# A change to a kernel

A Trainium2 kernel in raw Bass. Each change is traced through the code before it is run; then its result is given, and at the end why.

## The inputs

From the reference program:

~~~python
D_MODEL = 1024
BATCH = 1
SEQ = 512
DEPTH = 2
GRID_W = 64
CTX_LEN = 256
MLA_HEADS = 8
MLA_NOPE = 64
MLA_ROPE = 32
MLA_QK = MLA_NOPE + MLA_ROPE
MLA_V = 64
MLA_Q_RANK = 768
MLA_KV_RANK = 256
MLA_WIDTH = MLA_HEADS * MLA_V
MLA_SCALE = 1.0 / math.sqrt(MLA_QK)
NA_HEADS = 4
NA_HEAD_DIM = 64
NA_WIDTH = NA_HEADS * NA_HEAD_DIM
NA_WIN_R = 8
NA_WIN_C = 16
NA_SCALE = 1.0 / math.sqrt(NA_HEAD_DIM)
POOL_WINDOWS = (2, 4, 8, 16)
POOL_GROUPS = 4
POOL_GROUP_DIM = 64
POOL_WIDTH = POOL_GROUPS * POOL_GROUP_DIM
MIX_WIDTH = MLA_WIDTH + NA_WIDTH + POOL_WIDTH
IN_COLS = MLA_Q_RANK + MLA_KV_RANK + MLA_ROPE + 3 * NA_WIDTH + POOL_WIDTH
D_FF = 2816
N_MOD = 9
ROPE_BASE = 10000.0
Q_BLOCK = 128
EPS = 1e-6
kernel_name = "hybrid_mla_natten_pool_macaron_dit"
_drawn_inputs = setup_inputs
def setup_inputs(seed: int = 0) -> dict:
    key = jax.random.key(seed)
    ks = jax.random.split(key, 24)
    f32 = jnp.float32
    L = DEPTH
    def nrm(k, shape, s):
        return jax.random.normal(k, shape, f32) * s
    return {
        "x": nrm(ks[0], (BATCH, SEQ, D_MODEL), 1.0),
        "c": nrm(ks[1], (BATCH, D_MODEL), 1.0),
        "ctx": nrm(ks[2], (BATCH, CTX_LEN, D_MODEL), 1.0),
        "c_ctx": nrm(ks[3], (D_MODEL,), 1.0),
        "w_mod": nrm(ks[4], (L, D_MODEL, N_MOD * D_MODEL), 0.5 * D_MODEL ** -0.5),
        "b_mod": nrm(ks[5], (L, N_MOD * D_MODEL), 0.02),
        "w_ffn_gate": nrm(ks[6], (L, 2, D_MODEL, D_FF), D_MODEL ** -0.5),
        "w_ffn_up": nrm(ks[7], (L, 2, D_MODEL, D_FF), D_MODEL ** -0.5),
        "w_ffn_down": nrm(ks[8], (L, 2, D_FF, D_MODEL), D_FF ** -0.5),
        "w_in": nrm(ks[9], (L, D_MODEL, IN_COLS), D_MODEL ** -0.5),
        "g_cq": 1.0 + nrm(ks[10], (L, MLA_Q_RANK), 0.05),
        "w_q_up": nrm(ks[11], (L, MLA_Q_RANK, MLA_HEADS * MLA_QK), MLA_Q_RANK ** -0.5),
        "g_ckv": 1.0 + nrm(ks[12], (L, MLA_KV_RANK), 0.05),
        "w_kv_up": nrm(ks[13], (L, MLA_KV_RANK, MLA_HEADS * (MLA_NOPE + MLA_V)), MLA_KV_RANK ** -0.5),
        "g_mla_q": 1.0 + nrm(ks[14], (L, MLA_QK), 0.05),
        "g_mla_k": 1.0 + nrm(ks[15], (L, MLA_QK), 0.05),
        "g_na_q": 1.0 + nrm(ks[16], (L, NA_HEAD_DIM), 0.05),
        "g_na_k": 1.0 + nrm(ks[17], (L, NA_HEAD_DIM), 0.05),
        "na_rpb": nrm(ks[18], (L, NA_HEADS, 2 * NA_WIN_R - 1, 2 * NA_WIN_C - 1), 0.1),
        "w_pool": nrm(ks[19], (L, POOL_GROUPS, POOL_GROUP_DIM, POOL_GROUP_DIM), POOL_GROUP_DIM ** -0.5),
        "pool_scale": 1.0 + nrm(ks[20], (L, POOL_WIDTH), 0.05),
        "w_out": nrm(ks[21], (L, MIX_WIDTH, D_MODEL), MIX_WIDTH ** -0.5),
    }
def setup_inputs(seed=0):
    import zlib
    import numpy as np
    out = dict(_drawn_inputs(seed))
    spreads = {}
    factors = {'ctx': 3.042,
     'g_cq': 8.0,
     'g_ckv': 8.0,
     'g_mla_q': 8.0,
     'g_mla_k': 8.0,
     'g_na_q': 8.0,
     'g_na_k': 8.0,
     'na_rpb': 25.055,
     'pool_scale': 5.949}
    for name, (base, spread) in spreads.items():
        noise = np.random.default_rng([zlib.crc32(name.encode()), seed]).standard_normal(out[name].shape)
        drawn = base * np.exp(spread * noise) if base else spread * noise
        out[name] = __import__('jax').numpy.asarray(drawn.astype(out[name].dtype))
    for name, factor in factors.items():
        out[name] = (out[name] * factor).astype(out[name].dtype)
    return out
~~~

## The kernel

This version passes the check below. Parts that the changes do not touch are left out, as marked.

~~~python
from contextlib import ExitStack
import numpy as np
import concourse.bass as bass
from concourse import mybir
F32 = mybir.dt.float32
F32R = mybir.dt.float32r
ALU = mybir.AluOpType
ACT = mybir.ActivationFunctionType
AX_X = mybir.AxisListType.X
P = 128
D_MODEL = 1024
KD = D_MODEL // P
SEQ, CTX = 512, 256
# ... lines 14 to 55 left out
def units_of(l):
    tiles = TOK // P
    return [("qn", 0, t) for t in range(q_tiles(l))] + [("kn", 0, t) for t in range(tiles)] + \
        [("vn", 0, t) for t in range(tiles)] + [("q", g, t) for g in range(2) for t in range(q_tiles(l))] + \
        [("k", 0, t) for t in range(tiles)]
UNITS = [units_of(l) for l in range(DEPTH)]
# ... lines 62 to 66 left out
PIECES = [("qn", KD, 2560, NA_WIDTH, c * P, P) for c in range(2)] + [("kn", KD, 0, NA_WIDTH, c * P, P) for c in range(2)] + \
# ... lines 68 to 71 left out
T_P = len(MIX_TILES)
T_WO = T_P + len(PIECES)
PIECE_OF = {"qn": (0, 2, 2560, NA_WIDTH, NA_WIDTH, KD), "kn": (2, 4, 0, NA_WIDTH, NA_WIDTH, KD),
# ... lines 75 to 84 left out
for _l in range(DEPTH):
    for _fi in range(2):
# ... lines 87 to 90 left out
        if _fi == 0:
# ... lines 92 to 94 left out
            WIDTHS += [chunks * m for _, chunks, _, _, _, m in PIECES] + [KD * P] * KD
# ... lines 96 to 133 left out
def last_pair(inst, half):
    return max((v0 + b - 1 for _, b, _, v0 in FF_SEGS[inst][half] if v0 is not None), default=None)
FF_EXTRA = [[19, 31], [None] * 2, [None] * 2, [None] * 2]
def program(nc, x, c, ctx_in, c_ctx, w_mod, w_mod_rows, b_mod, w_gate, w_up, w_down, w_in, g_cq, w_q_up, g_ckv, w_kv_up,
            g_mla_q, g_mla_k, g_na_q, g_na_k, na_rpb, w_pool, pool_scale, w_out,
            k_ident, k_cos, k_sin, k_invcnt, out):
    with ExitStack() as ctx:
# ... lines 141 to 252 left out
        psum2 = ctx.enter_context(nc.psum_tensor("psum2", [P, 1024], F32))
# ... lines 254 to 269 left out
        n_sq, n_acc, n_sum, n_std, n_rstd = (sem(f"n_{k}") for k in ("sq", "acc", "sum", "std", "rstd"))
        n_t, n_hi, n_lo = (sem(f"n_{k}") for k in ("t", "hi", "lo"))
        n_spread, n_whole, n_lo_pool = (sem(f"n_{k}") for k in ("spread", "whole", "lo_pool"))
# ... lines 273 to 301 left out
        def split_hi(eng, t, w, done, raw=w_raw):
            if w == 0:
                return
            if done is not None:
                eng.wait_ge(acc_done, done.n(1))
            eng.wait_ge(w_loaded[t.odd], t.half(1, 16))
            eng.activation(w_hi[:, t.odd, 0:w], raw[:, t.odd, 0:w], ACT.Copy).then_inc(w_hi_done, 1)
        def split_lo(eng, t, w, raw=w_raw):
            if w == 0:
                return
            eng.wait_ge(w_hi_done, t.n(1))
            eng.tensor_tensor(w_lo[:, t.odd, 0:w], raw[:, t.odd, 0:w], w_hi[:, t.odd, 0:w].bitcast(F32),
                              ALU.subtract).then_inc(w_lo_done, 1)
        def read_out(o):
            return o.half(1)
        def product(eng, t, o, chunks, lhs, rhs, cols, at=lambda a: a):
            products(eng, [(t, o, lhs)], chunks, rhs, cols, None, at)
        def products(eng, outs, chunks, rhs, cols, before_chunk=None, at=lambda a: a):
# ... lines 320 to 349 left out
        norms = []
        def norm_parts(q):
            return ((0, SEQ, 0), (SEQ, TOK, 1)) if norms[q]["w"] == TOK else ((0, SEQ // 2, 0), (SEQ // 2, SEQ, 0))
        def squares_at(q):
            return (KD + 2) * q - (2 if q else 0)
        def adds_at(q):
            return squares_at(q) + q
        def sums_at(q):
            return 2 * q
        def chunks_at(q):
            return 2 * KD * q
        def on_pool(i):
            q, p, k = i // (2 * KD), i // KD % 2, i % KD
            return norms[q]["tail"] and k % 2 == 1 and not (norms[q]["late"] and p == 1)
        def pool_chunks(n):
            return sum(1 for i in range(n) if on_pool(i))
        def wait_low(eng, n):
            if n - pool_chunks(n):
                eng.wait_ge(n_lo, n - pool_chunks(n))
            if pool_chunks(n):
                eng.wait_ge(n_lo_pool, pool_chunks(n))
        def norm_square(eng, q, k):
            a0, w = adds_at(q), norms[q]["w"]
            if q:
                wait_low(eng, chunks_at(q))
            if not (a0 == 0 and k.const == 0):
                eng.wait_ge(n_acc, k.n(a0))
            eng.activation(sq[:, k.odd, 0:w], x_chunk(k.n(), w), ACT.Square).then_inc(n_sq, 1)
        def tail_square(eng, q, e, o):
            j, p = e % 2, e // 2
            a, b, _ = norm_parts(q)[p]
            if p:
                eng.wait_ge(acc_free[o.odd], read_out(o))
            else:
                eng.wait_ge(tail_read, 2 * (q - 1) + j + 1)
            eng.wait_ge(n_acc, adds_at(q) + KD - 2 + j)
            eng.activation(sq[:, j, a:b], xT[:, KD - 2 + j, a:b], ACT.Square).then_inc(n_sq, 1)
        def norm_clear(eng, q):
            if q:
                eng.wait_ge(n_sum, sums_at(q))
            eng.memset(acc[:, 0:norms[q]["w"]], 0.0).then_inc(n_acc, 1)
        def norm_add(eng, q, k):
            w = norms[q]["w"]
            eng.wait_ge(n_sq, k.n(squares_at(q) + 1))
            eng.wait_ge(n_acc, k.n(adds_at(q) + 1))
            eng.tensor_tensor(acc[:, 0:w], acc[:, 0:w], sq[:, k.odd, 0:w], ALU.add).then_inc(n_acc, 1)
        def tail_add(eng, q, e):
            a, b, _ = norm_parts(q)[e // 2]
            eng.wait_ge(n_sq, squares_at(q) + KD - 2 + e + 1)
            eng.wait_ge(n_acc, adds_at(q) + KD - 2 + e + 1)
            eng.tensor_tensor(acc[:, a:b], acc[:, a:b], sq[:, e % 2, a:b], ALU.add).then_inc(n_acc, 1)
        def tail_residual(eng, q, e, o):
            j, p = e % 2, e // 2
            a, b, m = norm_parts(q)[p]
            if p:
                eng.wait_ge(acc_done, o.n(1))
            else:
                eng.wait_ge(tail_done, 2 * (q - 1) + j + 1)
            x = xT[:, KD - 2 + j, a:b]
            eng.scalar_tensor_tensor(x, pair[o.odd][:, a:b], mv[:, 2, KD - 2 + j, m:m + 1], x, ALU.mult, ALU.add)\
               .then_inc(acc_free[o.odd] if p else tail_read, 1)
        SUM_AT = TOK
        def norm_tokens(q, p):
            a, b, _ = norm_parts(q)[p]
            return range(a // P, b // P)
        def norm_sum(eng, q, p):
            if q:
                eng.wait_ge(n_std, sums_at(q))
            eng.wait_ge(n_acc, adds_at(q) + (KD - 2 + 2 * (p + 1) if norms[q]["tail"] else KD) + 1)
            for tc in norm_tokens(q, p):
                last = eng.matmul(psum2[:, SUM_AT + tc:SUM_AT + tc + 1], acc[:, tc * P:(tc + 1) * P], ones[:, 0:1],
                                  start=True, stop=True)
            last.then_inc(n_sum, 1)
        def norm_std(eng, q, p):
            t = norm_tokens(q, p)
            eng.wait_ge(n_sum, sums_at(q) + (p + 1 if norms[q]["tail"] else 2))
            eng.activation(nstat[:, 0, t.start:t.stop], psum2[:, SUM_AT + t.start:SUM_AT + t.stop], ACT.Sqrt, bias=eps[:, 0:1],
                           scale=1.0 / D_MODEL).then_inc(n_std, 1)
        def norm_rstd(eng, q, p):
            t = norm_tokens(q, p)
            eng.wait_ge(n_std, sums_at(q) + p + 1)
            eng.reciprocal(nstat[:, 1, t.start:t.stop], nstat[:, 0, t.start:t.stop]).then_inc(n_rstd, 1)
        def norm_spread(eng, q, p):
# ... lines 433 to 438 stand in the diff
        def ring(q, p):
            return 2 if norms[q]["late"] and p == 1 else 4
        def norm_chunk(q, p, k):
            a, b, m = norm_parts(q)[p]
            return nt[:, k % ring(q, p), a:b], a, b, m, chunks_at(q) + KD * p + k
        def norm_scale(eng, q, p, k):
            t, a, b, m, at = norm_chunk(q, p, k)
            if k == 0:
                eng.wait_ge(n_spread, sums_at(q) + p + 1)
                eng.wait_ge(mv_ready, norms[q]["mods"])
                if p == 0:
                    wait_low(eng, chunks_at(q))
            if k >= ring(q, p):
                wait_low(eng, at - ring(q, p) + 1)
            eng.scalar_tensor_tensor(t, xT[:, k, a:b], mv[:, 0, k, m:m + 1], psum2[:, a:b], ALU.mult, ALU.mult)\
               .then_inc(n_t, 1)
        def norm_hi(eng, q, p, k):
            t, a, b, m, at = norm_chunk(q, p, k)
            eng.wait_ge(n_t, at + 1)
            eng.activation(h_hi[:, k, a:b], t, ACT.Identity, bias=mv[:, 1, k, m:m + 1]).then_inc(n_hi, 1)
            if on_pool(at):
                eng.activation(t, t, ACT.Identity, bias=mv[:, 1, k, m:m + 1]).then_inc(n_whole, 1)
        def norm_lo(eng, q, p, k):
            t, a, b, m, at = norm_chunk(q, p, k)
            eng.wait_ge(n_hi, at + 1)
            if on_pool(at):
                return
            eng.scalar_tensor_tensor(h_lo[:, k, a:b], t, mv[:, 1, k, m:m + 1], h_hi[:, k, a:b].bitcast(F32),
                                     ALU.add, ALU.subtract).then_inc(n_lo, 1)
        def norm_lo_pool(eng, q, p, k):
            t, a, b, m, at = norm_chunk(q, p, k)
            eng.wait_ge(n_whole, pool_chunks(at + 1))
            eng.tensor_tensor(h_lo[:, k, a:b], t, h_hi[:, k, a:b].bitcast(F32), ALU.subtract).then_inc(n_lo_pool, 1)
        def part_products(eng, o, chunks, lhs, rhs, a, b, before=None, done=None):
            for k in range(chunks):
                if before:
                    before(k)
                part_product(eng, o, k, lhs, rhs, a, b, k == 0, k == chunks - 1, done)
        def part_product(eng, o, k, lhs, rhs, a, b, first, end, done):
            (wh, wl), (rh, rl), dst = lhs(k), rhs(k, a, b), pair[o.odd][:, a:b]
            eng.matmul(dst, wh, rh, start=first, stop=False)
            eng.matmul(dst, wh, rl, start=False, stop=False)
            last = eng.matmul(dst, wl, rh, start=False, stop=end)
            if end and done is not None:
                last.then_inc(done, 1)
        LAG = 4
        def tail_pe(eng, q, tiles, chunks, rhs):
            def latent_sums(k):
                if k == chunks - 2:
                    norm_sum(eng, q, 0)
            def latent_spread(k):
                if k == 1:
                    norm_spread(eng, q, 0)
            for p, (a, b, _) in enumerate(norm_parts(q)):
                for j, (t, o) in enumerate(tiles):
                    if p == 0:
                        eng.wait_ge(w_lo_done, t.n(1))
                        eng.wait_ge(acc_free[o.odd], o.half())
                    else:
                        eng.wait_ge(tail_read, 2 * (q - 1) + j + 1)
                    before = (latent_sums, latent_spread)[j] if p else None
                    part_products(eng, o, chunks, wtile(t), rhs, a, b, before, acc_done if p else tail_done)
        def third_slot(k):
            return w3_hi[:, k * P:(k + 1) * P], w3_lo[:, k * P:(k + 1) * P]
        def open_pe(eng, q, tiles, cols):
            tail, at = norms[q]["tail"], chunks_at(q)
            lhs = [third_slot if tail and j == 0 else wtile(t) for j, (t, o) in enumerate(tiles)]
            if not tail:
                norm_spread(eng, q, 0)
                norm_spread(eng, q, 1)
                cs_spread_out(eng, 0)
# ... lines 510 to 515 stand in the diff
                        continue
                    if c == 0:
                        eng.wait_ge(w_lo_done, t.n(1))
                        if tail and norms[q]["w"] == TOK:
                            eng.wait_ge(tail_read, 2 * (q - 1) + j + 1)
                        else:
                            eng.wait_ge(acc_free[o.odd], o.half())
# ... lines 523 to 532 stand in the diff
                if not tail and j == 0:
                    cs_spread_out(eng, 1)
        def first_tile_hi(eng, t):
            eng.wait_ge(w_loaded[t.odd], t.half(1, 16))
            eng.activation(w3_hi[:, :], w_raw[:, t.odd, 0:KD * P], ACT.Copy).then_inc(w_hi_done, 1)
        def first_tile_lo(eng, t):
            eng.wait_ge(w_hi_done, t.n(1))
            eng.tensor_tensor(w3_lo[:, :], w_raw[:, t.odd, 0:KD * P], w3_hi[:, :].bitcast(F32), ALU.subtract)\
               .then_inc(w_lo_done, 1)
        def open_act(eng, q, tiles=None, rest=True):
            if tiles:
                (t6, o6), (t7, o7) = tiles
                tail_square(eng, q, 0, o6)
                first_tile_hi(eng, t6 + 2)
                tail_square(eng, q, 1, o7)
                norm_std(eng, q, 0)
                tail_square(eng, q, 2, o6)
            for k in range(KD):
# ... lines 551 to 566 stand in the diff
            if tiles:
                (t6, o6), (t7, o7) = tiles
                tail_residual(eng, q, 0, o6)
                tail_add(eng, q, 0)
                first_tile_lo(eng, t6 + 2)
                tail_residual(eng, q, 1, o7)
                tail_add(eng, q, 1)
                norm_rstd(eng, q, 0)
                tail_residual(eng, q, 2, o6)
            for k in range(0, KD, 2):
                norm_scale(eng, q, 0, k)
# ... lines 578 to 585 stand in the diff
                    split_lo(eng, Nth(1, 1, 0), WIDTHS[1])
                if tiles and k == 0:
                    tail_add(eng, q, 2)
# ... lines 589 to 609 stand in the diff
        def rest_dve(eng, q, n):
            for k in range(2 * n, min(2 * n + 2, KD)):
                norm_scale(eng, q, 1, k)
            for k in range(2 * n, min(2 * n + 2, KD)):
                norm_lo(eng, q, 1, k)
        def x_chunk(k, w):
            return xT[:, k, 0:w] if isinstance(k, int) else xT[:, bass.ds(k, 1), 0:w].rearrange("p a t -> p (a t)")
        X_NORM = {}
        mv_count = 0
        for l in range(DEPTH):
            for b in range(3):
                mv_count += 4
                X_NORM[l, b] = len(norms)
                norms.append(dict(w=SEQ if (l, b) == (DEPTH - 1, 2) else TOK, mods=mv_count, tail=(l, b) != (0, 0),
                                  late=(l, b) == (DEPTH - 1, 1)))
        def mod_ready(eng, tiles):
            eng.wait_ge(mod_started, 1)
            if tiles > START_MOD:
                eng.wait_ge(mod_step, (tiles // 2 - PAIR_0) * PAIR_STEPS)
        def mod_vectors(eng, l, b):
            mod_ready(eng, l * MOD_TILES + (3 * b + 2) * KD)
            for which, group, add in ((0, 3 * b + 1, 1.0), (1, 3 * b, 0.0)):
                u = l * MOD_TILES + group * KD
                for j in range(2):
                    eng.scalar_tensor_tensor(mv[:, which, :, j], mod[:, u:u + KD, j], add,
                                             vecs[:, l, V_BMOD + group * KD:V_BMOD + (group + 1) * KD],
                                             ALU.add, ALU.add).then_inc(mv_ready, 1)
        def gate_vectors(eng, l, b):
            mod_ready(eng, l * MOD_TILES + (3 * b + 3) * KD)
            group, u = 3 * b + 2, l * MOD_TILES + (3 * b + 2) * KD
            bias = vecs if b == 1 else vecs_half
            for j in range(2):
                eng.scalar_tensor_tensor(mv[:, 2, :, j], mod[:, u:u + KD, j], 1.0 if b == 1 else 0.5,
                                         bias[:, l, V_BMOD + group * KD:V_BMOD + (group + 1) * KD],
                                         ALU.mult, ALU.add).then_inc(gate_ready, 1)
            eng.wait_ge(gate_ready, 2 * (3 * l + b + 1))
        def mod_product(eng, n):
            for k in range(KD):
                if k % (KD // 2) == 0:
                    eng.wait_ge(mod_first_loaded[n][2 * k // KD], 16)
                last = eng.matmul(mod_row_ps[n], cs[:, k, :], mod_first[:, k, n * MOD_GROUP * P:(n + 1) * MOD_GROUP * P],
                                  start=k == 0, stop=k == KD - 1)
            last.then_inc(mod_done, 1)
        def mod_turn(eng):
            eng.wait_ge(mod_row_act, START_MOD // MOD_GROUP // 2)
            eng.wait_ge(mod_row_dve, START_MOD // MOD_GROUP // 2)
            for u in range(START_MOD):
                row = mod_rows[0:2, u // MOD_GROUP, u % MOD_GROUP * P:(u % MOD_GROUP + 1) * P]
                last = eng.transpose(pmid[:, 2 * u:2 * u + 2], row, ident[0:2, 0:2])
            last.then_inc(mod_turned, 1)
        MOD_ORDER = [1, 3, 0, 2]
        def mod_row_wait(eng, n):
            eng.wait_ge(mod_done, MOD_ORDER.index(n) + 1)
        PAIR_0, PAIR_STEPS = START_MOD // 2, 4
        def mod_load(eng, l, v):
            if not (v.stride == 0 and v.const == PAIR_0):
                eng.wait_ge(mod_step, v.n(-PAIR_0) * PAIR_STEPS)
            src = w_mod_rows[l].rearrange("(t a p) k -> p t a k", p=P, a=2)[:, v.n(-l * MOD_TILES // 2), :, :]
            eng.dma_start(mod_raw[:, :, :], src).then_inc(mod_loaded, 16)
        def cs_spread_out(eng, j):
            eng.wait_ge(mod_started, 1)
            if j:
                eng.wait_ge(cs_rows_done, j)
            for k in range(KD):
                last = eng.transpose(pmid[:, k * P:(k + 1) * P], cs[:, k, j:j + 1].broadcast_to([P, P]), ident[:, :])
            last.then_inc(cs_spread, 1)
        def cs_rows_copy(eng, j):
            eng.wait_ge(cs_spread, j + 1)
            eng.activation(cs_rows[:, j, :], pmid[:, 0:D_MODEL], ACT.Copy).then_inc(cs_rows_done, 1)
        def mod_dot(eng, v, a):
            if a == 0:
                eng.wait_ge(mod_loaded, v.n(1 - PAIR_0) * 16)
                eng.wait_ge(cs_rows_done, 2)
            for j in range(2):
                if not (v.stride == 0 and v.const == PAIR_0 and a + j == 0):
                    eng.wait_ge(mod_step, v.n(-PAIR_0) * PAIR_STEPS + (2 * a + j))
                eng.scalar_tensor_tensor(pmid[:, 0:D_MODEL], mod_raw[:, a, :], 1.0, cs_rows[:, j, :], ALU.mult, ALU.mult,
                                         accum_out=mod_out(v, a, j)).then_inc(mod_step, 1)
        def mod_out(v, a, j):
            u = v.n() * 2 + a
            return mod[:, u, j:j + 1] if isinstance(u, int) else mod[:, bass.ds(u, 1), j]
        NEXT_BLOCK = {0: (0, 1), 1: (1, 0), 2: (1, 1)}
# ... lines 692 to 700 left out
        def ff_pe(eng, inst):
            cols, at = (PARTS[:1], lambda a: a) if inst == 3 else (EVEN, even_at)
            for half in range(2):
                n0, o0 = FF_T0[inst] + 30 * half, FF_O0[inst] + 30 * half
                for a, b, _, v0 in FF_SEGS[inst][half]:
                    for i in steps(eng, a, b):
                        opening = half == 0 and (a, b) == (0, 1)
                        if opening:
                            open_pe(eng, X_NORM[inst // 2, 2 * (inst % 2)],
# ... lines 710 to 728 left out
                if crossing:
                    tail_pe(eng, X_NORM[NEXT_BLOCK[inst]], ff_tail(inst), HALF, s_moving)
# ... lines 731 to 752 left out
        def ff_tail(inst):
            return [(Nth(0, 1, FF_T0[inst] + 30 + 2 * HALF + KD - 2 + j), Nth(0, 1, FF_O0[inst] + 30 + 2 * HALF + KD - 2 + j))
                    for j in range(2)]
# ... lines 756 to 796 left out
        def ff_act(eng, inst):
            w = ff_cols(inst)[-1][1]
            eng.preload_act_table_set("silu_and_others")
            for half in range(2):
                n0, o0 = FF_T0[inst] + 30 * half, FF_O0[inst] + 30 * half
                s0 = (2 * inst + half) * HALF
                for a, b, _, _ in FF_SEGS[inst][half]:
                    for i in steps(eng, a, b):
# ... lines 805 to 810 left out
                        if not (inst and half == 0 and a == 0):
                            split_hi(eng, t + 2, width(n0 + 2, 2, a, b), o)
# ... lines 813 to 815 left out
                        split_hi(eng, t + 3, width(n0 + 3, 2, a, b), o + 1)
# ... lines 817 to 820 left out
                for a, b in [(i, i + 1) for i in range(KD // 2)] if final else ((0, 3), (3, 4 - squares)):
                    for i in steps(eng, a, b) if a < b else ():
                        for j in range(2):
                            t, o = Nth(i, 2, n0 + 2 * HALF + j), Nth(i, 2, o0 + 2 * HALF + j)
                            split_hi(eng, t + 2, width(n0 + 2 * HALF + 2 + j, 2, a, b), o)
                            if final and 2 * i + j:
                                out_copy(eng, 2 * i + j - 1)
                            if squares:
                                eng.wait_ge(acc_free[o.odd], read_out(o))
                                norm_square(eng, X_NORM[NEXT_BLOCK[inst]], Nth(i, 2, j))
# ... lines 831 to 833 left out
                if squares:
                    open_act(eng, X_NORM[NEXT_BLOCK[inst]], ff_tail(inst), inst != 2)
# ... lines 836 to 843 left out
        def ff_dve(eng, inst):
# ... lines 845 to 847 left out
            for half in range(2):
                n0, o0 = FF_T0[inst] + 30 * half, FF_O0[inst] + 30 * half
                s0 = (2 * inst + half) * HALF
                for a, b, _, v0 in FF_SEGS[inst][half]:
                    for i in steps(eng, a, b):
# ... lines 853 to 855 left out
                        else:
                            split_lo(eng, t + 2, width(n0 + 2, 2, a, b))
# ... lines 858 to 869 left out
                        split_lo(eng, t + 3, width(n0 + 3, 2, a, b))
# ... lines 871 to 879 left out
                elif squares:
                    norm_clear(eng, X_NORM[NEXT_BLOCK[inst]])
                for a, b in ((0, 3), (3, 4 - squares)):
                    for i in steps(eng, a, b) if a < b else ():
                        for j in range(2):
# ... lines 885 to 887 left out
                            split_lo(eng, t + 2, width(n0 + 2 * HALF + 2 + j, 2, a, b))
                            if squares:
                                norm_add(eng, X_NORM[NEXT_BLOCK[inst]], Nth(i, 2, j))
                if squares:
                    mod_vectors(eng, *NEXT_BLOCK[inst])
                    open_dve(eng, X_NORM[NEXT_BLOCK[inst]], ff_tail(inst), inst != 2)
        def mo(l, kind, c=0):
            return Nth(0, 1, MIX_O0[l] + (MIX_FEATURES + len(UNITS[l]) if kind == "wo" else MIX_OUT[kind, c]))
        def tile_at(n):
            return sum(1 for kind, _ in MIX_ORDER[0:n] if kind != "wpool")
# ... lines 898 to 911 left out
        for l in range(DEPTH):
            dve_n, act_n = EV_DVE[-1], EV_ACT[-1]
            for kind, g, t in UNITS[l]:
# ... lines 915 to 917 left out
                for _ in range(TURNS[kind]):
# ... lines 919 to 936 left out
        def latent_product(eng, t, dst, a, d):
            _, _, off, pitch, n, chunks = PIECE_OF["kv"]
# ... lines 939 to 967 left out
        def unit_product(eng, l, u):
            kind, g, t = UNITS[l][u]
            o = uo(l, u)
            _, p_end, off, pitch, n, chunks = PIECE_OF[unit_key(UNITS[l][u])]
# ... lines 972 to 1018 left out
        def mix_pe(eng, l):
            t0 = MIX_T0[l]
            open_pe(eng, X_NORM[l, 1], [(Nth(0, 1, t0 + n), mix_outs(l, n)[0]) for n in range(2)], len(q_cols(l)))
            for n, (kind, c) in enumerate(MIX_ORDER):
# ... lines 1023 to 1037 left out
                else:
                    if kind == "ckv" and c == 0:
                        wait_low(eng, chunks_at(X_NORM[l, 1] + 1))
# ... lines 1041 to 1065 left out
            tail_pe(eng, X_NORM[l, 2], mix_tail(l), KD, h_moving)
        def mix_tail(l):
            return [(Nth(0, 1, MIX_T0[l] + T_WO + KD - 2 + j), mo(l, "wo") + (KD - 2 + j)) for j in range(2)]
# ... lines 1069 to 1072 left out
        def mix_tile_load(eng, l, n):
            t = Nth(0, 1, MIX_T0[l] + n)
            if n >= T_P:
                kind, chunks, _, _, c0, m = PIECES[n - T_P]
# ... lines 1077 to 1105 left out
        def wo_load(eng, l, t, raw=w_raw):
# ... lines 1107 to 1139 left out
        def piece_views(l, p):
            _, chunks, off, pitch, c0, m = PIECES[p]
# ... lines 1142 to 1145 left out
        def piece_hi(eng, l, p):
            t, raw, hi, _ = piece_views(l, p)
# ... lines 1148 to 1189 left out
        def mix_act(eng, l):
            t0 = MIX_T0[l]
            for n, (kind, c) in enumerate(MIX_ORDER):
# ... lines 1193 to 1199 left out
                if kind in ("cq", "ckv"):
                    o = outs[0]
                    i, added, w, acc_x, hi, _, gain = latent(l, kind, c)
# ... lines 1203 to 1211 left out
                if kind != "wpool" and 0 < n and tile_at(n) + 2 < T_P:
                    split_hi(eng, t + 2, KD * P, outs[0])
# ... lines 1214 to 1216 left out
                if l == DEPTH - 1:
                    rest_act(eng, X_NORM[l, 1], n)
# ... lines 1219 to 1273 left out
            for i in steps(eng, 0, 3):
                for j in range(2):
                    t, o = Nth(i, 2, t0 + T_WO + j), Nth(i, 2, mo(l, "wo").const + j)
                    split_hi(eng, t + 2, width(t0 + T_WO + 2 + j, 2, 0, 3), o)
                    eng.wait_ge(acc_free[o.odd], read_out(o))
                    norm_square(eng, X_NORM[l, 2], Nth(i, 2, j))
            open_act(eng, X_NORM[l, 2], mix_tail(l))
        def mix_dve(eng, l):
            t0 = MIX_T0[l]
            eng.wait_ge(gain_scaled, 4)
            for n, (kind, c) in enumerate(MIX_ORDER):
# ... lines 1285 to 1313 left out
                elif kind != "wpool" and tile_at(n) + 2 < T_P:
                    split_lo(eng, t + 2, KD * P)
# ... lines 1316 to 1318 left out
                if l == DEPTH - 1:
                    rest_dve(eng, X_NORM[l, 1], n)
# ... lines 1321 to 1330 left out
            for s in range(len(units) + 2):
# ... lines 1332 to 1346 left out
                if s >= 2 and units[s - 2][0] in ("qn", "kn"):
                    kind_e, _, t_e = units[s - 2]
# ... lines 1349 to 1408 left out
            norm_clear(eng, X_NORM[l, 2])
            for i in steps(eng, 0, 3):
                for j in range(2):
                    t, o = Nth(i, 2, t0 + T_WO + j), Nth(i, 2, mo(l, "wo").const + j)
                    residual(eng, o, Nth(i, 2, j).n(), [(a, b, p, a) for p, (a, b) in enumerate(cols)])
                    split_lo(eng, t + 2, width(t0 + T_WO + 2 + j, 2, 0, 3))
                    norm_add(eng, X_NORM[l, 2], Nth(i, 2, j))
            mod_vectors(eng, l, 2)
            open_dve(eng, X_NORM[l, 2], mix_tail(l))
# ... lines 1418 to 1536 left out
        def att_group(l, c):
            kind, i, j, q0, _ = chunk_info(l, c)
# ... lines 1539 to 1565 left out
        def biased(l, c):
            kind, _, _, q0, _ = chunk_info(l, c)
            return kind == "na" and q0 < SEQ
        def bias_tables(l, c):
            kind, i, j, _, _ = chunk_info(l, c)
# ... lines 1571 to 1593 left out
        def attention_pe(eng, l):
# ... lines 1595 to 1600 left out
            for s in range(n + 4):
# ... lines 1602 to 1640 left out
                if s >= 4:
                    b, part = (s - 4) // 2, s % 2
                    kind, i, j, q0, keys = chunk_info(l, 2 * b)
                    tiles = [[k for k in range(TOK // P) if k >= SEQ // P or 0 <= k - near(kind, x)[0] < near(kind, x)[1]]
                             for x in (q0, q0 + P)]
                    kc = sorted(set(tiles[0] + tiles[1]), key=lambda k: (k >= SEQ // P, not all(k in t for t in tiles), k))
# ... lines 1647 to 1656 left out
                    for k in kc[:len(kc) // 2] if part == 0 else kc[len(kc) // 2:]:
                        c1, c2 = [h for h in range(2) if k in tiles[h]][0], [h for h in range(2) if k in tiles[h]][-1] + 1
# ... lines 1659 to 1668 left out
        def attention_split_hi(eng, l, g, which=slice(None)):
            for src, hi, lo in splits(g, q_width(l))[1][which]:
                eng.activation(hi, src, ACT.Copy).then_inc(a_hi, 1)
        def attention_act(eng, l):
            c0, n = ATT_C0[l], n_chunks(l)
            eng.wait_ge(ev_dve, EV_DVE[l + 1])
            for s in range(n + 5):
# ... lines 1676 to 1679 left out
                if 2 <= s < n + 2:
# ... lines 1681 to 1683 left out
                    kind, _, _, q0, keys = chunk_info(l, c)
# ... lines 1685 to 1693 left out
                if s >= 5 and s % 2 and s < n + 4:
                    b = (s - 5) // 2
                    kind, i, j, q0, _ = chunk_info(l, 2 * b)
# ... lines 1697 to 1743 left out
        def attention_dve(eng, l):
# ... lines 1745 to 1750 left out
            for s in range(n + 5):
# ... lines 1752 to 1755 left out
                if s >= 6 and s % 2 == 0:
                    b = (s - 6) // 2
                    kind, i, j, q0, _ = chunk_info(l, 2 * b)
# ... lines 1759 to 1761 left out
                    eng.tensor_tensor(y, y, psum2[r, bank:bank + 2 * P], ALU.add).then_inc(a_added, 1)
                    eng.wait_ge(a_added, c0 // 2 + b + 1)
                    eng.tensor_tensor(y, y, psum2[r, bank + 2 * P:bank + 4 * P], ALU.mult).then_inc(a_out, 1)
                if 2 <= s < n + 2:
                    c = s - 2
                    kind, _, _, q0, keys = chunk_info(l, c)
                    for a, b in keys:
                        d = moved(kind, q0, a)
                        if a < SEQ:
                            eng.wait_ge(a_latent_hi, latent_parts(l, c) + 1)
                        else:
                            eng.wait_ge(a_pth, c0 + c + 1)
                        eng.tensor_tensor(pt_lo[:, (a + d) // P:(b + d) // P, c % 4, :],
                                          pmid[:, a:b].rearrange("p (k q) -> p k q", q=P),
                                          pt_hi[:, (a + d) // P:(b + d) // P, c % 4, :].bitcast(F32), ALU.subtract)\
                           .then_inc(a_latent_lo if a < SEQ else a_ptl, 1)
                if n + 1 <= s < n + 3:
                    t = Nth(0, 1, MIX_T0[l] + T_WO + s - n - 1)
                    eng.wait_ge(w_hi_done, t.n(1))
                    eng.tensor_tensor(wo_lo[:, s - n - 1, :], wo_first[:, t.odd, :], wo_hi[:, s - n - 1, :].bitcast(F32),
                                      ALU.subtract).then_inc(w_lo_done, 1)
                if 1 <= s <= n and s % 2 == 0:
                    c = s - 1
                    eng.wait_ge(a_exp, c0 + c + 1)
                    if c >= STATS:
                        eng.wait_ge(a_pv, c0 // 2 + (c - STATS) // 2 + 1)
                    two = slice((c - 1) % STATS, (c - 1) % STATS + 2)
                    eng.reciprocal(stat[:, two, 2:3], stat[:, two, 1:2]).then_inc(a_rsum, 2)
        blocks = ["ff0", "mix0", "ff1", "ff2", "mix1", "ff3"]
        block = ctx.enter_context(nc.Block())
        def first_mod_load(eng, n):
            cols = slice(n * MOD_GROUP * P, (n + 1) * MOD_GROUP * P)
            for h in range(2):
                k = slice(h * KD // 2, (h + 1) * KD // 2)
                eng.dma_start(mod_first[:, k, cols], w_mod[0].rearrange("(k p) m -> p k m", p=P)[:, k, cols])\
                   .then_inc(mod_first_loaded[n][h], 16)
        @block.sync
        def _(sp):
            sp.dma_start(crows[0:KD, :], c.rearrange("a (k p) -> (a k) p", p=P)).then_inc(c_loaded, 16)
            sp.dma_start(crows[KD:2 * KD, :], c_ctx.rearrange("(k p) -> k p", p=P)).then_inc(c_loaded, 16)
            sp.dma_start(ident[:, :], k_ident).then_inc(const_loaded, 16)
            for tc in range(TOK // P):
                src = x[0, tc * P:(tc + 1) * P, :] if tc < SEQ // P else ctx_in[0, tc * P - SEQ:(tc + 1) * P - SEQ, :]
                sp.dma_start(x_rows[:, tc, :], src).then_inc(x_loaded[tc], 16)
            for n in MOD_ORDER[2:]:
                first_mod_load(sp, n)
            first_loads(sp, blocks[0])
            for dst, src in ((cos_t, k_cos), (sin_t, k_sin)):
                sp.dma_start(dst[:, :, :], src).then_inc(table_loaded, 16)
            for l in range(DEPTH):
                for which, v in enumerate((g_mla_q, g_mla_k)):
                    row = v[l, NOPE:QK]
                    sp.dma_start(gain_r[:, l, which, :], bass.AP(row.tensor, row.offset, [[0, P], [1, ROPE]]))\
                      .then_inc(table_loaded, 16)
            for b, following in zip(blocks, blocks[1:] + [None]):
                if b[:2] == "ff":
                    ff_sp(sp, int(b[2]), following)
                else:
                    mix_sp(sp, int(b[3]))
                    first_loads(sp, following)
            for i in range(KD // 2):
                out_store(sp, i, range(ROWS if i < KD // 2 - 1 else ROWS // 2))
            sp.wait_ge(out_stored, 16 * ROWS * (KD // 2))
        N_VEC = DEPTH * 10
        @block.gpsimd
        def _(pool):
            pool.memset(vrows[:, :, :], 0.0).then_inc(vec_zero, 1)
            pool.memset(ones[:, :], 1.0).then_inc(const_set, 1)
            pool.memset(eps[:, :], EPS).then_inc(const_set, 1)
            pool.wait_ge(vec_zero, 1)
            for l in range(DEPTH):
                for row, v in ((V_BMOD, b_mod), (V_GCQ, g_cq), (V_GCKV, g_ckv), (V_PSC, pool_scale)):
                    src = v[l].rearrange("(k p) -> k p", p=P)
                    pool.dma_start(vrows[row:row + src.shape[0], l, :], src).then_inc(vec_loaded, 16)
                for row, v in ((V_GQ, g_mla_q), (V_GK, g_mla_k)):
                    pool.dma_start(vrows[row:row + 1, l, 0:QK], v[l:l + 1, :]).then_inc(vec_loaded, 16)
                for row, v in ((V_GNQ, g_na_q), (V_GNK, g_na_k)):
                    for a in (0, NA_DIM):
                        pool.dma_start(vrows[row:row + 1, l, a:a + NA_DIM], v[l:l + 1, :]).then_inc(vec_loaded, 16)
            for b in blocks:
# ... lines 1842 to 1850 stand in the diff
            pe.wait_ge(c_loaded, 32)
            pe.transpose(psum2[:, 512:512 + 2 * KD], crows[0:2 * KD, :], ident[0:2 * KD, 0:2 * KD]).then_inc(c_turned, 1)
            pe.wait_ge(cs_ready, 2)
            mod_product(pe, MOD_ORDER[0])
            for o in range(TOK // P):
                pe.wait_ge(x_loaded[o], 16)
                if o >= 2:
                    pe.wait_ge(acc_free[o % 2], o // 2)
                for k in range(KD):
                    last = pe.transpose(pair[o % 2][:, k * P:(k + 1) * P], x_rows[:, o, k * P:(k + 1) * P], ident[:, :])
                last.then_inc(acc_done, 1)
            mod_product(pe, MOD_ORDER[1])
            pe.wait_ge(const_set, 2)
            mod_product(pe, MOD_ORDER[2])
            pe.wait_ge(vec_loaded, 16 * N_VEC)
            for l in range(DEPTH):
                o = TOK // P + l
                pe.wait_ge(acc_free[o % 2], o // 2)
                pe.transpose(pair[o % 2][:, 0:P], vrows[:, l, :], ident[:, :]).then_inc(acc_done, 1)
            pe.wait_ge(mod_row_act, 1)
            norm_sum(pe, X_NORM[0, 0], 0)
            norm_sum(pe, X_NORM[0, 0], 1)
            mod_product(pe, MOD_ORDER[3])
            mod_turn(pe)
            for b in blocks:
                if b[:2] == "ff":
                    ff_pe(pe, int(b[2]))
                else:
                    mix_pe(pe, int(b[3]))
        @block.scalar
        def _(act):
            for n in MOD_ORDER[:2]:
                first_mod_load(act, n)
            act.wait_ge(const_loaded, 16)
            act.activation(ident_r[:, :], ident[:, :], ACT.Copy).then_inc(ident_ready, 1)
            act.wait_ge(c_turned, 1)
            for j in range(2):
                act.activation(cs[:, :, j], psum2[:, 512 + j * KD:512 + (j + 1) * KD], ACT.Silu).then_inc(cs_ready, 1)
            act.wait_ge(const_set, 2)
            for o in range(TOK // P):
                act.wait_ge(acc_free[o % 2], o // 2 + 1)
            for k in range(KD):
                norm_square(act, X_NORM[0, 0], Nth(k, 0, k))
            for n in MOD_ORDER[1::2]:
                mod_row_wait(act, n)
                act.activation(mod_rows[0:2, n, :], mod_row_ps[n], ACT.Copy).then_inc(mod_row_act, 1)
                if n == MOD_ORDER[1]:
                    norm_std(act, X_NORM[0, 0], 0)
                    norm_std(act, X_NORM[0, 0], 1)
            for t in range(2):
                split_hi(act, Nth(t, 1, 0), WIDTHS[t], None)
            for b in blocks:
                if b[:2] == "ff":
                    inst = int(b[2])
                    if inst == 0:
                        open_act(act, X_NORM[0, 0])
                    ff_act(act, inst)
                else:
                    mix_act(act, int(b[3]))
        @block.vector
        def _(dve):
            for tc in range(TOK // P):
                o = tc
                dve.wait_ge(acc_done, o + 1)
                if tc < SEQ // P:
                    grid = pair[o % 2][:, :].rearrange("p (k r g c) -> p k r g c", k=KD, g=COL_GROUPS, c=COLS)
                    for r in range(P // GRID_W):
                        last = dve.tensor_copy(x_grid[:, :, tc * P // GRID_W + r, :, :], grid[:, :, r, :, :])
                else:
                    last = dve.tensor_copy(xT[:, :, tc * P:(tc + 1) * P], pair[o % 2][:, :].rearrange("p (k t) -> p k t", k=KD))
                last.then_inc(acc_free[o % 2], 1)
            norm_clear(dve, X_NORM[0, 0])
            for k in range(KD):
                norm_add(dve, X_NORM[0, 0], Nth(k, 0, k))
            for l in range(DEPTH):
                o = TOK // P + l
                dve.wait_ge(acc_done, o + 1)
                dve.tensor_copy(vecs[:, l, :], pair[o % 2][:, 0:P]).then_inc(acc_free[o % 2], 1)
            for l in range(DEPTH):
                dve.wait_ge(acc_free[l], N_START // 2)
# ... lines 1931 to 1941 left out
            norm_rstd(dve, X_NORM[0, 0], 0)
            norm_rstd(dve, X_NORM[0, 0], 1)
# ... lines 1944 to 1946 left out
            for b in blocks:
                if b[:2] == "ff":
                    inst = int(b[2])
                    if inst == 0:
                        mod_vectors(dve, 0, 0)
                        open_dve(dve, X_NORM[0, 0])
# ... lines 1953 to 2004 left out
~~~

## The check

Each version is built for the chip and then run in the instruction-level simulator with its race detector on. The run must end, and the outputs must be finite and agree with the reference within bounds. A version can fail by a data race, a semaphore race, a deadlock, NaN or inf, wrong values, a read of memory that it has not written, or a refusal by the build. The simulator fills memory that was never written with NaN and refuses most reads of bytes that still belong to an earlier tile.

## Change 1, to the kernel above

~~~diff
--- before.py
+++ after.py
@@ -433,6 +433,8 @@
             eng.wait_ge(n_rstd, sums_at(q) + p + 1)
             if q and p == 0:
                 wait_low(eng, chunks_at(q))
+            if p == 1 and norms[q]["w"] == SEQ:
+                eng.wait_ge(n_t, chunks_at(q) + KD)
             for tc in norm_tokens(q, p):
                 last = eng.transpose(psum2[:, tc * P:(tc + 1) * P], nstat[:, 1, tc:tc + 1].broadcast_to([P, P]), ident[:, :])
             last.then_inc(n_spread, 1)
@@ -510,6 +512,10 @@
             (a, b, _), (a2, b2, _) = norm_parts(q)
             done = acc_done if cols == 1 else None
             for k in range(KD + LAG):
+                if tail and k == 4:
+                    norm_sum(eng, q, 1)
+                if tail and k == 6:
+                    norm_spread(eng, q, 1)
                 for j, (t, o) in ((1, tiles[1]), (0, tiles[0])):
                     c = k - LAG * j
                     if not 0 <= c < KD:
@@ -523,10 +529,6 @@
                     if j == 0:
                         wait_low(eng, at + c + 1)
                     part_product(eng, o, c, lhs[j], h_moving, a, b, c == 0, c == KD - 1, done)
-                if tail and k == 4:
-                    norm_sum(eng, q, 1)
-                if tail and k == 6:
-                    norm_spread(eng, q, 1)
             for j, (t, o) in enumerate(tiles if cols == 2 else ()):
                 eng.wait_ge(acc_free[o.odd], o.half())
                 part_products(eng, o, KD, lhs[j], h_moving, a2, b2, lambda k: wait_low(eng, at + KD + k + 1), acc_done)
@@ -551,16 +553,15 @@
                 norm_hi(eng, q, 0, k)
                 if tiles and k == 3:
                     split_hi(eng, t7 + 2, KD * P, o7)
+                    tail_square(eng, q, 3, o7)
                 if tiles and k == 4:
-                    tail_square(eng, q, 3, o7)
-                if tiles and k == 6:
                     norm_std(eng, q, 1)
-            if tiles:
-                split_hi(eng, t6 + 4, KD * P, o6)
             if not tiles and q == 0:
                 cs_rows_copy(eng, 0)
             for k in range(KD if rest else 0):
                 norm_hi(eng, q, 1, k)
+            if tiles:
+                split_hi(eng, t6 + 4, KD * P, o6)
             if not tiles and q == 0:
                 cs_rows_copy(eng, 1)
         def open_dve(eng, q, tiles=None, rest=True):
@@ -578,8 +579,6 @@
                 norm_scale(eng, q, 0, k + 1)
                 if k == 0 and not tiles:
                     split_lo(eng, Nth(0, 1, 0), WIDTHS[0])
-                if tiles and k == 6:
-                    norm_rstd(eng, q, 1)
                 norm_lo(eng, q, 0, k)
                 norm_lo(eng, q, 0, k + 1)
                 if k == 0 and not tiles:
@@ -589,21 +588,21 @@
                 if tiles and k == 2:
                     tail_residual(eng, q, 3, o7)
                     split_lo(eng, t7 + 2, KD * P)
+                    tail_add(eng, q, 3)
                 if tiles and k == 4:
-                    tail_add(eng, q, 3)
+                    norm_rstd(eng, q, 1)
             for k in range(0, KD if rest else 0, 2):
                 norm_scale(eng, q, 1, k)
                 norm_scale(eng, q, 1, k + 1)
                 norm_lo(eng, q, 1, k)
                 norm_lo(eng, q, 1, k + 1)
-        def open_pool(eng, q, tiles):
-            (t6, o6), _ = tiles
+            if tiles:
+                split_lo(eng, t6 + 4, KD * P)
+        def open_pool(eng, q):
             for p in range(2):
                 for k in range(KD):
                     if on_pool(chunks_at(q) + KD * p + k):
                         norm_lo_pool(eng, q, p, k)
-                if p == 0:
-                    split_lo(eng, t6 + 4, KD * P)
         def rest_act(eng, q, n):
             for k in range(2 * n, min(2 * n + 2, KD)):
                 norm_hi(eng, q, 1, k)
@@ -1842,9 +1841,9 @@
                 n = int(b[-1])
                 if b[:3] == "mix":
                     mix_pool(pool, n)
-                    open_pool(pool, X_NORM[n, 2], mix_tail(n))
+                    open_pool(pool, X_NORM[n, 2])
                 elif n < 3:
-                    open_pool(pool, X_NORM[NEXT_BLOCK[n]], ff_tail(n))
+                    open_pool(pool, X_NORM[NEXT_BLOCK[n]])
         @block.tensor
         def _(pe):
             pe.wait_ge(const_loaded, 16)
~~~

### Trace

1. The hunks in order.
 - `norm_spread`: part 1 of a norm with `w == SEQ` first waits `n_t`; it writes psum2.
 - `open_pe`: `norm_sum(q,1)` at k=4 and `norm_spread(q,1)` at k=6 come before that trip's products instead of after.
 - `open_act`: `tail_square(3)` moves to k=3, `norm_std(1)` to k=4, and `split_hi(t6+4)` to after the part 1 loop.
 - `open_dve`: `norm_rstd(1)` moves from inside k=6 to the end of k=4, `tail_add(3)` to the end of k=2, and a new `split_lo(t6+4)` comes last.
 - `open_pool`: the `split_lo` and the `tiles` argument go; both callers change. Touched, among others: `w_hi`, `w_lo`, `w_hi_done`, `w_lo_done`, `sq`, `acc`, `nstat`, psum2.

2. The new wait. Only norm q=5, block (1,2), has `w == SEQ`. Its parts are columns 0–255 and 256–511 of psum2, which is 512 fp32 and so one 2 KiB bank. For the others, part 1 is columns 512–767, in the second bank. In the q=5 case VectorE reads `psum2[:, 0:256]` in `norm_scale` for part 0, and a transpose into columns 256–511 would share the bank; the Trainium skill (PSUM) says two engines in one bank and quadrant collide. Is the value right? `n_t` rises once per scale, 16 per norm, so after part 0 it is `chunks_at(5) + 8` = 80 + 8 = 88. The wait is `chunks_at(q) + KD` = 88. All eight reads are therefore complete. Earlier norms add their full 16 too: q=4 leaves part 1 to `rest_dve`, which runs k=2n and 2n+1 up to KD. The bank conflict is closed by `eng.wait_ge(n_t, chunks_at(q) + KD)`.

3. Can that wait hang? PE stands at k=6 before its products. VectorE must issue scales 6 and 7, each with `wait_low(eng, at - ring(q, p) + 1)`, ring 4: chunk 6 needs chunk 2's low part, chunk 7 needs chunk 3's. Those come from VectorE and GpSimd, not from PE. `norm_rstd(1)` stands before scale 6 on VectorE and needs only `n_std`, followed next.

4. Statistics chain in the tail case. ACT after hi 3: `split_hi(t7+2)`, which needs `acc_done` for o7, made in `tail_pe` before `open_pe`; then `tail_square(3)`, which waits `acc_free[o7.odd]` at `read_out(o7)`. That increment is `tail_residual(3)` on VectorE at k=2, after `norm_lo` 2 and 3, whose `n_hi` increments come from hi 2 and hi 3, already ahead on ACT. VectorE's `split_lo(t7+2)` waits `w_hi_done` from the `split_hi` that precedes the square. `tail_add(3)` waits `n_sq` from that square, whose own need, the residual, stands earlier on VectorE. No loop so far.

5. PE at k=4: `norm_sum(q,1)` needs `n_acc` at `adds_at(q) + 8 - 2 + 4 + 1` = `adds_at + 11`. The norm gives 1 clear, 6 adds and 4 tail adds = 11; for q=1, `adds_at` = 10 - 2 + 1 = 9, and q=0 indeed gave 9. What PE did before: k=0..3 products of tile 0, needing low parts 0 to 3. Low 1 and 3 are GpSimd's, and they need `n_whole` from ACT hi 1 and 3. Hi 3 precedes the new square. So PE reaches k=4 with nothing owed to VectorE's k=4 trip.

6. ACT then does hi 4, needing scale 4, which VectorE issues after `tail_add(3)`; then `norm_std(1)` on `n_sum`, given by PE at k=4. VectorE at k=4: scales 4 and 5, `norm_lo(4)`, then `norm_lo(5)`, which waits `n_hi` at+6 even though it returns for a GpSimd chunk. Hi 5 comes on ACT after `norm_std(1)`. Does `norm_std(1)` need VectorE past k=2? Only through scale 4, which hi 4 needs and VectorE issues before `norm_lo(5)`, and through the sum, which needs `tail_add(3)` and nothing later. Then `norm_rstd(1)` runs, and PE's k=6 spread gets its `n_rstd`. PE at k=5 needs low 5 from GpSimd after hi 5, also available. The chain ends without a cycle.

7. Banks on the earlier sum. `psum2[:, SUM_AT + tc]` is columns 768 up, second bank. Might ACT still read `norm_std(0)` there? PE has already passed `norm_spread(q,0)`, which waits `n_rstd`, itself after `n_std`. Spread 1 in the second bank for TOK norms waits for `norm_rstd(1)`, which follows `norm_std(1)`'s read. VectorE's part 0 scales read the first bank only, and part 1 scales wait `n_spread` at `sums_at + 2`. Open accumulation groups are in `pair`; the spread clears bits in psum2 banks only.

8. `sq` and `acc`. `tail_square(3)` writes `sq[:, 1, a:b]` after `n_acc` reaches `adds_at + 7`, that is after the clear and six adds, so k=5's add has read slot 1; e=1 used the other columns. The squared `xT` is fresh through `acc_free`. The four tail adds stay in the order 0, 1, 2, 3 on VectorE, each waiting for the count before it.

9. The moved `split_lo(t6+4)`. It waits `w_hi_done` at `t.n(1)`. ACT keeps the order t6+2, t7+2, t6+4, so that count means this tile. WAR on its `w_lo` slot: the last reader is tile t6, since t6+2 went to `w3_hi`/`w3_lo`; `split_hi` waited `acc_done` for o6, and the wait on ACT carries this over. `w_lo_done` is now raised by VectorE for all three, in tile order, so no count can be met by a different engine's tile. Operands are in SBUF, legal for VectorE, and the same function is already called there.

10. Can postponing both splits starve PE? Within `open_pe`, tile 0 uses `third_slot` and tile 1 uses t7+2. Part 1's products wait `wait_low(eng, at + KD + k + 1)`, which needs spread 1, scales, hi and low, none of which needs t6+4. ACT's part 1 hi loop needs only scales; VectorE's part 1 loop needs hi and GpSimd lows. Tile t6+4 is first needed afterwards. Its load was already required by ACT's `split_hi`; the lines that issue it are left out, but its visible requirement, freeing the raw slot by `first_tile_lo`, is far earlier.

11. q=4: `rest` is false, so ACT goes from hi 7 straight to `split_hi(t6+4)` and VectorE to `split_lo`. Spread 1 stays in the second bank until `rest_dve`, as the loop order already had it.

12. Removing `split_lo` from GpSimd takes away only its `w_hi_done` wait; `norm_lo_pool` has its own `n_whole` wait. Part 1 `h_lo` writes follow spread 1, which PE issues after its earlier reads of that region. The q=0 path has no tail: in `open_pe` both moved calls are guarded by `tail`, the ACT and VectorE moves by `tiles`, and `cs_rows_copy` order is unchanged.

13. Weighing: no fault was found. The riskiest new access is the part 1 spread of q=5 into the bank that the part 0 scales read, now ahead of the k=6 products; the `n_t` wait closes it. The next risk, a cycle among ACT, VectorE and PE at k=3 to 6, closes in steps 4 to 6. The forecast is a pass, with a little doubt left for the unprinted load lines.

Verdict before the run: it passes the check (chance of passing: 88 in 100).

### Result

The version passed the check. It also gave the right result on a Trainium2 chip.

## Why change 1 passed

A near version failed with a data race:

~~~text
PsumBankConflict: PSUM bank conflict (core 0): PE WRITE(psum2) and the earlier DVE READ(psum2) both use PSUM bank 6, partitions 0-31, and nothing orders them: the earlier instruction is DVE instruction #1917 and engine PE is only synchronized with DVE instructions through #1915.
[cut]
~~~

From that version to this one:

~~~diff
--- before.py
+++ after.py
@@ -434,4 +434,6 @@
             if q and p == 0:
                 wait_low(eng, chunks_at(q))
+            if p == 1 and norms[q]["w"] == SEQ:
+                eng.wait_ge(n_t, chunks_at(q) + KD)
             for tc in norm_tokens(q, p):
                 last = eng.transpose(psum2[:, tc * P:(tc + 1) * P], nstat[:, 1, tc:tc + 1].broadcast_to([P, P]), ident[:, :])
~~~

The place most easily broken is the part 1 spread of the one norm with `w == SEQ` (q = 5). Its parts are columns 0–255 and 256–511 of `psum2`, together one 2 KiB bank, so PE's transposes share a bank with VectorE's part 0 `norm_scale` reads.

In the kernel before the change, `norm_rstd(eng, q, 1)` stood after scales 6 and 7 on VectorE, so the spread's `n_rstd` wait covered all eight reads. The change issues it at the end of the k = 4 trip, ahead of scales 6 and 7, so `n_rstd` no longer covers them. The added `eng.wait_ge(n_t, chunks_at(q) + KD)` does: 80 + 8 = 88, the count after the last part 0 scale.

The near version lacks only that wait. Its message names a PE write of `psum2` against a DVE read, with PE synchronized through #1915 and the read at #1917. That fits `norm_rstd`, then scales 6 and 7; the pairing is likely, since the message prints no function names.

The rule that two engines must not use one bank and quadrant at once comes from the message and the Trainium skill's PSUM page. The wait makes no cycle: scales 6 and 7 need only earlier low parts, and PE has already issued the sum at k = 4.

The trace in hindsight. The forecast was right. Step 2 decided it: q = 5 has both parts in one bank, and the count is 80 + 8 = 88; step 3 shows that the wait cannot hang. Recounts agree for 11 increments of `n_acc` in step 5 and `adds_at + 7` in step 8. The trace did not say what protected this bank before: the `n_rstd` wait, while `norm_rstd` followed scale 7. Step 10 rests on left-out load lines and on the unprinted first use of the tile at t6 + 4; the passing run settles that doubt for these inputs.

To carry over. When a producer's step is moved earlier on its queue, list which other reads its semaphore wait had been covering. For a PSUM write, check by bank rather than by column, and for the shape where two parts fall in the same bank.
